# A change to a kernel

A Trainium2 kernel in raw Bass. Each change is traced through the code before it is run; then its result is given, and at the end why.

## The inputs

From the reference program:

~~~python
D_MODEL = 1024
BATCH = 1
SEQ = 256
DEPTH = 2
D_MIX = D_MODEL
SSD_INNER = D_MODEL // 2
SSD_HEAD_DIM = 64
SSD_HEADS = SSD_INNER // SSD_HEAD_DIM
SSD_GROUPS = 2
SSD_HEADS_PER_GROUP = SSD_HEADS // SSD_GROUPS
SSD_STATE = 64
SSD_CONV = 4
SSD_CHUNK = 128
SSD_CONV_DIM = SSD_INNER + 2 * SSD_GROUPS * SSD_STATE
DT_MIN = 0.001
DT_MAX = 0.1
MLA_HEADS = 4
MLA_Q_RANK = D_MODEL // 4
MLA_KV_RANK = D_MODEL // 8
MLA_NOPE = 64
MLA_ROPE = 32
MLA_V = 64
MLA_OUT = MLA_HEADS * MLA_V
MLA_SCALE = (MLA_NOPE + MLA_ROPE) ** -0.5
MLA_Q_BLOCK = 128
ROPE_THETA = 10000.0
GM_GROUPS = 4
GM_GROUP_DIM = 64
GM_WIDTH = GM_GROUPS * GM_GROUP_DIM
GM_CHUNK = 128
IN_SIZES = (SSD_INNER, SSD_INNER, SSD_GROUPS * SSD_STATE, SSD_GROUPS * SSD_STATE, SSD_HEADS,
            MLA_Q_RANK, MLA_KV_RANK, MLA_ROPE, GM_WIDTH, GM_WIDTH)
D_IN = sum(IN_SIZES)
D_FF = 2816
N_EXPERTS = 8
TOP_K = 2
DN_ALPHA = (2 * DEPTH) ** 0.25
DN_BETA = (8 * DEPTH) ** -0.25
LN_EPS = 1e-5
RMS_EPS = 1e-6
def setup_inputs(seed=0):
    out = dict(first_inputs(seed))
    for name, value in second_inputs(seed + 1).items():
        if name != "x":
            out[name + "_2"] = value
    return out
def setup_inputs(seed=0):
    import zlib
    import numpy as np
    out = dict(_drawn_inputs(seed))
    spreads = {}
    factors = {'ssd_conv_b': 3.813,
     'ssd_d': 4.956,
     'ssd_norm_w': 4.964,
     'mla_q_norm': 8.0,
     'mla_kv_norm': 8.0,
     'gm_ln_g': 8.0,
     'gm_ln_b': 8.0,
     'b_mod_2': 3.017,
     'norm_mix_2': 8.0,
     'moba_q_norm_2': 8.0,
     'moba_k_norm_2': 8.0,
     'moba_out_norm_2': 8.0,
     'diff_q_norm_2': 8.0,
     'diff_k_norm_2': 8.0,
     'diff_lambda_2': 4.617,
     'diff_subln_2': 8.0,
     'norm_ffn_2': 7.094}
    for name, (base, spread) in spreads.items():
        noise = np.random.default_rng([zlib.crc32(name.encode()), seed]).standard_normal(out[name].shape)
        drawn = base * np.exp(spread * noise) if base else spread * noise
        out[name] = __import__('jax').numpy.asarray(drawn.astype(out[name].dtype))
    for name, factor in factors.items():
        out[name] = (out[name] * factor).astype(out[name].dtype)
    return out
~~~

## The kernel

This version passes the check below. Parts that the changes do not touch are left out, as marked.

~~~python
from contextlib import ExitStack, nullcontext
import concourse.bass as bass
from concourse import mybir
F32 = mybir.dt.float32
I32 = mybir.dt.int32
F32R = mybir.dt.float32r
ALU = mybir.AluOpType
ACT = mybir.ActivationFunctionType
AXX = mybir.AxisListType.X
ALPHA = (2 * 2) ** 0.25
LAM_INIT = [0.2, 0.35550906759096926]
MLA_SCALE = 96 ** -0.5
# ... lines 13 to 29 left out
class Counting:
    def wait_ge(self, sem, value):
        return self
# ... lines 33 to 38 left out
    def If(self, cond):
        return nullcontext()
# ... lines 41 to 53 left out
        before, self.held[b] = self.held[b], key
# ... lines 55 to 58 left out
def hybrid_kernel(nc, a, out):
    ctx = ExitStack()
    with ctx:
# ... lines 62 to 66 left out
        def spaced(at=AT):
# ... lines 68 to 101 left out
        both = sb("both", [128, 16])
# ... lines 103 to 134 left out
        bank = [ctx.enter_context(nc.psum_tensor(f"bank{i}", [128, 512], F32)) for i in range(8)]
# ... lines 136 to 343 left out
        main, many, few = Signals("main"), Signals("many"), Signals("few")
# ... lines 345 to 350 left out
        signals = [*main.all(), *many.all(), *few.all(), s_acc, s_pool, *s_drain, *s_ring, s_c2, s_cst, s_x, s_pa, s_pb, s_pd,
                   s_sm, s_ang, *s_rows.values(), s_ws, s_mla, s_out, *s_bias.values()]
        counting = [True]
        def at(*name):
            if counting[0]:
                return main.act.sem, 0
            return when[name]
# ... lines 358 to 385 left out
        def tensor_program(pe):
# ... lines 387 to 952 left out
            def moe_all():
                y_free = {("moe", e): [("r", 2, t, h) if e == 0 else ("many", e - 1, "kept", t, h) for t in range(2) for h in range(2)] for e in range(8)}
                swiglu(many, [("moe", e) for e in range(8)], 3, y_free)
# ... lines 956 to 1006 left out
                        pe.wait_ge(*at("few", "uT", G))
                        for c in range(2):
                            z = slice(512 * (G % 2) + 256 * (i % 2) + 128 * c, 512 * (G % 2) + 256 * (i % 2) + 128 * c + 128)
                            for h in range(2):
                                w = slice(1024 * c + 512 * h, 1024 * c + 512 * h + 512)
                                x = product(Y[e % 2][h][:, :], uhf[:, z], ulf[:, z], wh[:, w], wl[:, w], i == 0 and c == 0, i == 10 and c == 1)
                        x.then_inc(*s.prod(("few", "down", G), ("use", "few", ("moe", e, "w2", i))))
                def scatter(e, t):
                    for h in range(2):
                        ps, z = psum("scatter", e, t, h), slice(512 * h, 512 * h + 512)
                        if t == 0:
                            pe.wait_ge(*at("few", "GT", e))
                            pe.wait_ge(*at("few", "y", e, h))
                        if e == 7:
                            x = pe.matmul(ps[:, :], GT[:, 1, 128 * t:128 * t + 128].bitcast(F32), yg[:, z], start=True, stop=True)
                            x.then_inc(*s.small(("few", "scattered", e, t, h)))
                            continue
                        pe.matmul(ps[:, :], GT[:, e % 2, 128 * t:128 * t + 128], yh[:, z], start=True, stop=False)
                        x = pe.matmul(ps[:, :], GT[:, e % 2, 128 * t:128 * t + 128], ylo[:, z], start=False, stop=True)
                        x.then_inc(*s.small(("few", "scattered", e, t, h)))
                for G in range(49):
                    e, g = divmod(G, 6)
                    if e < 8:
                        up(G, "w1")
                        up(G, "w3")
                        if g == 0:
                            places_turned(e)
                        if g in (1, 2) and e:
                            scatter(e - 1, g - 1)
                        if g in (3, 4) and e % 2 == 0:
                            for q in range(2):
                                gather(e // 2 + 1, 2 * (g - 3) + q)
                    else:
                        turn(G - 1)
                    if G:
                        down(G - 1)
                scatter(7, 0)
                scatter(7, 1)
                busy(4)
            pe.wait_ge(*at("cst"))
            pe.wait_ge(*at("c rows"))
            ps = psum("c")
            x = pe.transpose(ps[:, 0:16], prmC[0:16, :], ident[0:16, 0:16])
            x.then_inc(*main.turn(("c turned",)))
            busy(11, ps=Y[1][1])
            gemv(ON_PE[0])
            pe.wait_ge(*at("pD rows"))
            x = pe.transpose(Y[1][0][:, 0:80], prmD[0:80, :], ident[0:80, 0:80])
            x.then_inc(*main.turn(("pD turned",)))
            to_features(("h", 0), XN, [[("xn", 0, 0)], [("xn", 0, 1)]])
            busy(24, ps=Y[1][1])
            gemv(ON_PE[1])
            first_sum(0)
            busy(22, ps=Y[1][1])
            first_sum(1)
            pe.wait_ge(*at("pA rows"))
            pe.wait_ge(*at("pB rows"))
            pe.wait_ge(*at("pD"))
            pe.transpose(Y[1][0][:, 128:210], prmA[0:82, :], ident[0:82, 0:82])
            x = pe.transpose(Y[1][0][:, 256:292], prmB[0:36, :], ident[0:36, 0:36])
            x.then_inc(*main.turn(("pA turned",), ("pB turned",)))
            busy(3, ps=Y[1][1])
            mixer1(0, 0)
            summed((0, "end"))
            together(1)
            to_features(("h", 1), XN, [[("xn", 1, 0)], [("xn", 1, 1, 0)]], second_half=("xn", 1, 1, 1))
            busy(2, ("r", 0, 0, 0))
            swiglu(main, [("ffn", 0)], 1, {("ffn", 0): [("r", 0, t, h) for t in range(2) for h in range(2)]})
            summed((1, "end"))
            together(2)
            to_features(("h", 2), XN, [[("xn", 2, 0)], [("xn", 2, 1, 0)]], second_half=("xn", 2, 1, 1))
            busy(2, ("r", 1, 0, 0))
            mixer1(1, 2)
            summed((2, "end"))
            together(3)
            to_features(("h", 3), XN, [[("xn", 3, 0)], [("xn", 3, 1, 0)]], second_half=("xn", 3, 1, 1))
            busy(2, ("r", 2, 0, 0))
            router()
            gather_first(0)
            gather_first(1)
# ... lines 1087 to 1093 stand in the diff
            R.i, R.held = state[0], list(state[1])
            with pe.Else():
                moe_picked()
                for z in (few.prod, few.turn, few.small):
                    pe.wait_ge(*z.last())
            pe.drain().then_inc(*s_drain[0](("drained", 0)))
            R.held = [None] * 4
            for e in range(2):
                pe.wait_ge(*at("drained", e))
            for l in range(2):
                m = 4 + 2 * l
                if l:
                    together(m)
                else:
                    summed((m, "start"))
                    busy(14)
                    busy(14, ("ln", 4, 1, "var"))
                    busy(14, ("x", 4, 0, 1))
                to_features(("h", m), XN, [[("n", m, 0)], [("n", m, 1, 0)]], second_half=("n", m, 1, 1))
                busy(2, *([("r", 5, 0, 0)] if l else []))
                mixer2(l, m)
                summed((m, "end"))
                together(m + 1)
                to_features(("h", m + 1), XN, [[("n", m + 1, 0)], [("n", m + 1, 1, 0)]], second_half=("n", m + 1, 1, 1))
                busy(2, ("r", m, 0, 0))
                swiglu(main, [("ffn2", l)], m + 1, {("ffn2", l): [("r", m, t, h) for t in range(2) for h in range(2)]})
                summed((m + 1, "end"))
        def mla_heads(l):
            M = ("m1", l)
            return [dict(qk=[(qTm[:, h, :], kTm[:, h, :])], v=lambda t, h=h: Vtok[:, t, h, :], out=lambda t, h=h: ov1[:, t, h, :],
                         w=[(*M, nm, hp) for nm in ("qT", "kT") for hp in range(2)] if h == 0 else [], wv=[]) for h in range(4)]
        def qk(gi, h):
            return QK[64 * (h % 2):64 * (h % 2) + 64, gi, h // 2, :]
        def moba_heads(l):
            M = ("m2", l)
            return [dict(qk=[(qk(0, h), qk(1, h))], v=lambda t, h=h: VT[:, t, 64 * h:64 * h + 64], n=64, dst=YK[:, :, 64 * h:64 * h + 64],
                         w=[(*M, "group", g, h // 4) for g in range(2)] if h % 4 == 0 else [],
                         wv=[(*M, "v", h // 4)] if h % 4 == 0 else []) for h in range(8)]
        def diff_heads(l):
            M = ("m2", l)
            return [dict(qk=[(qk(2, 2 * h), qk(3, 2 * h)), (qk(2, 2 * h + 1), qk(3, 2 * h + 1))],
                         v=lambda t, h=h: VT[:, t, 512 + 128 * h:640 + 128 * h], n=128, dst=YK[:, :, 512 + 128 * h:640 + 128 * h],
                         w=[(*M, "group", g, h // 2) for g in (2, 3)] if h % 2 == 0 else [],
                         wv=[(*M, "v", 2 + h // 2)] if h % 2 == 0 else [], lam=lam[:, l:l + 1]) for h in range(4)]
        def sums_of(A, i, c):
            if A[-1] == "diff":
                return stat(4, *A, "sum", i)[:, 2 * c:2 * c + 2]
            n = 4 if A[-1] == "mla" else 8
            return stat(2 * n, *A, "sums").rearrange("p (t h) -> p t h", t=2)[:, :, i]
        def scalar_program(act):
            done, roots = [0], {}
            def high_halves(s, upto):
                while done[0] <= upto:
                    i = done[0]
                    n = where[split[i]]
                    act.wait_ge(*at("arrived", n))
                    if i >= NH:
                        j = i - NH
                        if moe0 <= j <= moe1 < i:
                            act.wait_ge(*at("drained", 0))
                        else:
                            act.wait_ge(*at("use", used_in(s, j), split[j]))
                    z = 1344 if split[i][0] == "win" and split[i][2] == 2048 else SLOT
                    act.activation(ring_hi[i % NH][:, 0:z], ring[n % NS][:, 0:z], ACT.Copy).then_inc(*s.hi(("hi", home(s, i), i)))
                    done[0] += 1
            def sd(name, ss):
                act.wait_ge(*at(*name, "var"))
                act.activation(ss, ss, ACT.Sqrt).then_inc(*main.act((*name, "sd")))
            def summed(place):
                for m, j in sums.get(place, []):
                    if j == 2:
                        for h in range(2):
                            act.wait_ge(*at("gatesum", m, h))
                            if h == 0 and m >= NG:
                                act.wait_ge(*at("r", m - NG, 1, 1))
                            ps = R2.of("gatesum", 0, h) if m == 0 else R.of("gatesum", m, h)
                            act.activation(gate[m % NG][:, 512 * h:512 * h + 512], ps[:, :], ACT.Identity, bias=(ones[:, 0:1] if m < 4 else 0.0)).then_inc(
                                *main.act(("gate", m, h), ("free", "gatesum", m, h)))
            def roots_next():
                if "roots" in roots:
                    act.wait_ge(*roots["roots"])
                act.activation(warm[:, :], ones[:, 0:1], ACT.Sqrt).then_inc(*main.act())
                roots["roots"] = main.act.last()
# ... lines 1177 to 1569 left out
            def moe_all():
                swiglu(many, *[("moe", e) for e in range(8)])
# ... lines 1572 to 1613 left out
                    if g == 1 and e:
                        results(e - 1)
                    if g == 4 and e % 2 == 0:
                        rows_of(p, 0, experts_of(p))
                    act.wait_ge(*at("few", "up", G, "w1"))
                    if G:
                        act.wait_ge(*at("few", "u", G - 1))
                    act.activation(su[:, 0:c], R.of("up", G, "w1")[:, 0:c], ACT.Silu).then_inc(*s.act(("few", "silu", G), ("free", "up", G, "w1")))
                    if G == 0:
                        act.activation(xh, XN[:, :, :], ACT.Copy).then_inc(*s.act(("few", "xh")))
                    if g == 0 and e % 2 and e < 7:
                        for half in range(2):
                            high_rows(e + 1, half)
                    if g == 1:
                        places_turned(e)
                    if g == 5 and e % 2 == 0:
                        high_rows(e + 1, 1)
                    high_halves(s, feeds(s, ("moe", e, "w3", g, 0)))
                    if g == 4 and e % 2 == 0:
                        rows_of(p, 1, experts_of(p))
                    high_halves(s, feeds(s, ("moe", e, "w3", g, halves_of(g)[-1])))
                    if g == 4 and e % 2 == 0:
                        high_rows(e + 1, 0)
                def down(G):
                    e, g = divmod(G, 6)
                    for i in results_of(g):
                        high_halves(s, feeds(s, ("moe", e, "w2", i)))
                for G in range(49):
                    if G < 48:
                        group(G)
                    else:
                        turn(G - 1)
                    if G:
                        down(G - 1)
            for r0, nm in ((0, "c"), (8, "c_2")):
                act.dma_start(prmC[r0:r0 + 8, :], a[nm].rearrange("o (k p) -> (o k) p", p=128)).then_inc(*s_c2(("c rows",)))
            def rows(tile, landed, r0, src):
                act.dma_start(tile[r0:r0 + src.shape[0], 0:src.shape[1]], src).then_inc(*landed)
            for i in range(5):
                g, b = (a["ln0_g"], a["ln0_b"]) if i == 0 else (a["post_ln_g"][(i - 1) // 2, (i - 1) % 2], a["post_ln_b"][(i - 1) // 2, (i - 1) % 2])
                rows(prmD, s_pd(), 16 * i, g.rearrange("(k p) -> k p", p=128))
                rows(prmD, s_pd(("pD rows",)), 16 * i + 8, b.rearrange("(k p) -> k p", p=128))
            act.wait_ge(*at("c turned"))
            act.activation(csil[:, :], R.of("c")[:, 0:16], ACT.Silu).then_inc(*main.act(("c silu",), ("free", "c")))
            act.wait_ge(*at("cst"))
            act.wait_ge(*at("eps"))
            layer_norm(0)
            for l in range(2):
                b0 = 18 * l
                rows(prmB, s_pb(), b0, a["norm_mix_2"][l].rearrange("(k p) -> k p", p=128))
                rows(prmB, s_pb(), b0 + 8, a["norm_ffn_2"][l].rearrange("(k p) -> k p", p=128))
                for h in range(2):
                    rows(prmB[:, 64 * h:64 * h + 64], s_pb(), b0 + 16, a["moba_out_norm_2"][l:l + 1, :])
                rows(prmB, s_pb(("pB rows",)), b0 + 17, a["diff_subln_2"][l:l + 1, :])
            summed((0, "start"))
            modulated(0)
            high_halves(main, 1)
            act.wait_ge(*at("angles"))
            for i, z in ((1, slice(544, 560)), (0, slice(576, 592))):
                x = act.activation(rp2[:, i, :, :], PT[:, z].rearrange("p (t c) -> p t c", t=2), ACT.Sin)
            x.then_inc(*main.act(("sines",)))
            act.wait_ge(*at("lambda sums"))
            act.activation(le[:, :], le[:, :], ACT.Exp).then_inc(*main.act(("lambda exp",)))
            mixer1(0, 0)
            summed((0, "end"))
            layer_norm(1)
            modulated(1)
            swiglu(main, ("ffn", 0))
            summed((1, "end"))
            layer_norm(2)
            modulated(2)
            mixer1(1, 2)
            summed((2, "end"))
            layer_norm(3)
            modulated(3)
            high_halves(main, moe0 + EARLY - 1)
            summed((3, "router"))
            act.wait_ge(*at("router margins"))
            act.activation(rv2, rv2, ACT.Exp).then_inc(*main.act(("router exp",)))
            first_rows()
# ... lines 1694 to 1700 stand in the diff
            done[0] = begun
            with act.Else():
                moe_picked()
                for z in (few.hi, few.act):
                    act.wait_ge(*z.last())
            act.drain().then_inc(*s_drain[1](("drained", 1)))
            roots_next()
            for t in range(2):
                v = stat(4, "ln", 4)[:, 2 * t + 1:2 * t + 2]
                act.wait_ge(*at("ln", 4, t, "var"))
                act.activation(v, v, ACT.Sqrt, bias=eps[:, 0:1]).then_inc(*main.act(("ln", 4, t, "sd")))
            high_halves(main, moe1 + 1)
            for l in range(2):
                m = 4 + 2 * l
                rms_rows(m, lambda t, h: ("r", 5, t, h) if l else ("x", 4, t, h))
                summed((m, "start"))
                modulated(m)
                mixer2(l, m)
                summed((m, "end"))
                rms_rows(m + 1, lambda t, h: ("r", m, t, h))
                modulated(m + 1)
                swiglu(main, ("ffn2", l))
                summed((m + 1, "end"))
        def vector_program(dve):
            vec = main.vec
            done, mods_left = [0], [key for key, _ in plan if key[0] == "mod" and key not in ON_PE]
            begins = {key[1:3]: key for key in reversed(mods_left)}
            def settled():
                dve.wait_ge(*vec.last())
            def gemv(key):
                _, m, j, p = key
                w, v = ring[where[key] % NS][:, :].rearrange("p (k c) -> p k c", k=2), sums_at(m, j)[0]
                if key == begins[m, j]:
                    dve.wait_ge(*at("bias", m, j))
                    if m == 0 and j == 0:
                        dve.wait_ge(*at("c silu"))
                dve.wait_ge(*at("arrived", where[key]))
                for k in range(2):
                    col = 2 * p + k + (0 if m < 4 else 8)
                    if key != begins[m, j] or k:
                        dve.wait_ge(*s_acc.last())
                    x = dve.scalar_tensor_tensor(v, w[:, k, :], csil[:, col:col + 1], v, ALU.mult, ALU.add)
                    x.then_inc(*s_acc(("mod used", m, j, p), ("acc", m, j)))
            def first_columns(j):
                dve.wait_ge(*at("sum", 0, j))
                ps = Y[0][j][:, 0:512:64]
                if j == 0:
                    dve.tensor_copy(cols[:, 0, 0:8], ps).then_inc(*vec(("cols", 0, 0)))
                    return
                dve.scalar_tensor_tensor(lnc[:, :], ps, 1.0, pD[:, 8:16], ALU.add, ALU.mult).then_inc(*vec())
                settled()
                dve.tensor_tensor(cols[:, 0, 0:8], cols[:, 0, 0:8], lnc[:, :], ALU.add)
                dve.scalar_tensor_tensor(cols[:, 0, 8:16], ps, 1.0, pD[:, 0:8], ALU.add, ALU.mult).then_inc(*vec(("cols", 0, 1)))
            def summed(place):
                for m, j in sums.get(place, []):
                    while ("mod", m, j, 3) in mods_left:
                        gemv(mods_left.pop(0))
                    if m == 0 and j < 2:
                        first_columns(j)
                        continue
                    if j == 2:
                        continue
                    dve.wait_ge(*at("sum", m, j))
                    columns_of(m, j, R.of("sum", m, j))
                    main.vec.when["free", "sum", m, j] = main.vec.last()
            def together(m):
                for j in range(2):
                    while ("mod", m, j, 3) in mods_left:
                        gemv(mods_left.pop(0))
                dve.wait_ge(*at("sums", m))
                for j in range(2):
                    columns_of(m, j, both[:, 8 * j:8 * j + 8])
            def columns_of(m, j, ps):
                if j == 0:
                    x = dve.tensor_copy(cols[:, m, 0:8], ps[:, 0:8])
                elif m < 4:
                    dve.wait_ge(*at("pD"))
                    dve.scalar_tensor_tensor(lnc[:, :], ps[:, 0:8], 1.0, pD[:, 16 * m + 8:16 * m + 16], ALU.add, ALU.mult).then_inc(*vec())
                    settled()
                    dve.tensor_tensor(cols[:, m, 0:8], cols[:, m, 0:8], lnc[:, :], ALU.add)
# ... lines 1781 to 1899 left out
            def swiglu(s, *keys):
                groups = [(key, g) for key in keys for g in range(6)]
                for G, (key, g) in enumerate(groups):
# ... lines 1903 to 1928 left out
                    if key[0] == "moe" and g == 0 and key[1]:
                        kept(key[1] - 1)
                result_block(s, key, 10)
                if key[0] == "moe":
                    kept(7)
# ... lines 1934 to 1937 left out
            def kept(e):
                for t in range(2):
                    for h in range(2):
                        dve.wait_ge(*at("many", "moe", e, "result", t, h) if e == 7 else at("many", "moe", e, "down", 10, t))
# ... lines 1942 to 1944 left out
                        else:
                            dve.wait_ge(*at("many", e - 1, "kept", t, h))
                            x = dve.scalar_tensor_tensor(YK[:, t, c], Y[t][h][:, :], sc, YK[:, t, c], ALU.mult, ALU.add)
                        x.then_inc(*many.vec(("many", e, "kept", t, h)))
# ... lines 1949 to 2402 left out
            def moe_all():
                layer_rows(3, YK, (0,), many)
                swiglu(many, *[("moe", e) for e in range(8)])
                for t in range(2):
                    for h in range(2):
                        residual(3, t, h, lambda t, h: YK[:, t, 512 * h:512 * h + 512], lambda t, h: [("many", 7, "kept", t, h)], many)
                        sums_spread(t, h, many)
# ... lines 2410 to 2483 left out
                        low_halves(s, feeds(s, ("moe", e, "w2", i)))
                        if after % 6 == 4 and after // 6 % 2 == 0:
                            p = after // 12 + 1
                            rows_of(p, 2 + i % 2, experts_of(p))
                def weighed(t):
                    for h in range(2):
                        c = slice(512 * h, 512 * h + 512)
                        dve.wait_ge(*at("gate", 3, h))
                        dve.wait_ge(*at("free", "scatter", 6, t, h))
                        dve.tensor_tensor(YK[:, t, c], YK[:, t, c], gate[0][:, c], ALU.mult).then_inc(*s.vec())
                        dve.wait_ge(*s.vec.last())
                        dve.scalar_tensor_tensor(YK[:, t, c], X[:, t, c], ALPHA, YK[:, t, c], ALU.mult, ALU.add).then_inc(*s.vec())
                def scatter(e, t):
                    for h in range(2):
                        c, ps = slice(512 * h, 512 * h + 512), R.of("scatter", e, t, h)
                        dve.wait_ge(*at("few", "scattered", e, t, h))
                        if e == 7:
                            x = dve.scalar_tensor_tensor(XN[:, t, c], ps[:, :], comb[:, t, e:e + 1], YK[:, t, c], ALU.mult, ALU.add)
                        elif e == 0:
                            x = dve.tensor_scalar(YK[:, t, c], ps[:, :], comb[:, t, e:e + 1], None, ALU.mult)
                        else:
                            dve.wait_ge(*at("free", "scatter", e - 1, t, h))
                            x = dve.scalar_tensor_tensor(YK[:, t, c], ps[:, :], comb[:, t, e:e + 1], YK[:, t, c], ALU.mult, ALU.add)
                        x.then_inc(*s.vec(("free", "scatter", e, t, h)))
                        if e == 7:
                            sums_spread(t, h, s)
                def last_results():
                    dve.wait_ge(*at("few", "scattered", 6, 1, 1))
                    dve.wait_ge(*at("few", "down", 47))
                    for h in range(2):
                        z = slice(512 * h, 512 * h + 512)
                        dve.tensor_tensor(yg[:, z], Y[1][h][:, :], gate[0][:, z], ALU.mult).then_inc(*s.vec(("few", "y", 7, h)))
                for G in range(49):
                    if G < 48:
                        group(G)
                    else:
                        turn(G - 1)
                    if G:
                        down(G - 1, G)
                last_results()
                scatter(7, 0)
                scatter(7, 1)
            def parameters(nm, dst, ps):
                dve.wait_ge(*at(nm + " turned"))
                dve.tensor_copy(dst[:, :], ps).then_inc(*vec((nm,)))
            for t in range(2):
                for h in range(2):
                    statistics(0, t, h, X, ("x",))
                spread(0, t)
            for t in range(2):
                normalized(0, t, X)
            for _ in range(3):
                gemv(mods_left.pop(0))
            parameters("pD", pD, Y[1][0][:, 0:80])
            for _ in range(3):
                gemv(mods_left.pop(0))
            summed((0, "start"))
            modulated(0)
            low_halves(main, 1)
            parameters("pA", pA, Y[1][0][:, 128:210])
            parameters("pB", pB, Y[1][0][:, 256:292])
            mixer1(0, 0)
            summed((0, "end"))
            boundary(0, sums_in, lambda t, h: [("Y", "wout", 0, t, h)])
            together(1)
            modulated(1)
            swiglu(main, ("ffn", 0))
            summed((1, "end"))
            boundary(1, sums_in, lambda t, h: [("main", "ffn", 0, "result", t, h)])
            together(2)
            modulated(2)
            mixer1(1, 2)
            summed((2, "end"))
            boundary(2, sums_in, lambda t, h: [("Y", "wout", 1, t, h)])
            together(3)
            modulated(3)
            router()
            summed((3, "router"))
            low_halves(main, moe0 + EARLY - 1)
            first_rows()
# ... lines 2564 to 2570 stand in the diff
            done[0] = begun
            mods_left[:], s_acc.n = summed_up
            with dve.Else():
                moe_picked()
                for z in (few.lo, few.vec):
                    dve.wait_ge(*z.last())
            experts_rows(YTr)
            dve.drain().then_inc(*s_drain[2](("drained", 2), *(("r", 3, t, h) for t in range(2) for h in range(2))))
            for l in range(2):
                m = 4 + 2 * l
                if l:
                    together(m)
                else:
                    root(4, 0)
                    scaled(4)
                    summed((m, "start"))
                modulated(m)
                mixer2(l, m)
                caught_up("ffn2", l, "w1", 0, 0)
                summed((m, "end"))
                rms_boundary(m, sums_in, lambda t, h: [("Y", "wout2", l, t, h)])
                together(m + 1)
                modulated(m + 1)
                swiglu(main, ("ffn2", l))
                summed((m + 1, "end"))
                if l == 0:
                    rms_boundary(5, sums_in, lambda t, h: [("main", "ffn2", 0, "result", t, h)])
            for t in range(2):
                for h in range(2):
                    residual(7, t, h, sums_in, lambda t, h: [("main", "ffn2", 1, "result", t, h)])
        def gpsimd_program(pool):
            def row(dst, src, landed):
                pool.dma_start(dst, src.partition_broadcast(128)).then_inc(*landed)
            def bias(m, *js):
                for j in js:
                    v, before = sums_at(m, j)
                    if before:
                        pool.wait_ge(*at("sum", *before))
                    elif m:
                        pool.wait_ge(*at("Y", "wout" if m == 2 else "wout2", 0, 1, 1))
                    landed = s_bias["own" if m not in (2, 6) or m == 2 and j == 2 else "yt" if m == 2 else "qk", j]
                    pool.memset(v, 0.0).then_inc(*s_pool())
                    pool.wait_ge(*s_pool.last())
                    src = a["ada_b"][m // 2, m % 2] if m < 4 else a["b_mod_2"][(m - 4) // 2, 3072 * (m % 2):3072 * (m % 2) + 3072]
                    pool.dma_start(v[0:1, :], src[1024 * j:1024 * j + 1024].rearrange("(o n) -> o n", o=1)).then_inc(*landed(("bias", m, j)))
            def ln_rows(i, rows, g, b):
                landed = s_rows["YK" if rows is YK else "QK" if rows is rows1 else "YT"]
                row(rows[:, 0, :], g, landed())
                row(rows[:, 1, :], b, landed(("ln rows", i)))
            def spatial_rows(l):
                row(gmr[:, 0, :], a["gm_ln_g"][l], s_ws())
                row(gmr[:, 1, :], a["gm_ln_b"][l], s_ws())
                pool.dma_start(wsr[:, :, :], a["gm_w_s"][l].rearrange("g t s -> t g s")).then_inc(*s_ws(("ws", l)))
            def latent_weights(l):
                pool.dma_start(mlaw[:, 0:768].rearrange("p (k c) -> p k c", k=2), krows(a["mla_w_qb"][l])).then_inc(*s_mla())
                pool.dma_start(mlaw[:, 768:1280], a["mla_w_kvb"][l]).then_inc(*s_mla(("mlaw", l)))
            def edges(l):
                if l:
                    pool.wait_ge(*at("sum", 2, 1))
                pool.memset(xc[:, :, 0:3], 0.0).then_inc(*s_pool(("m1", l, "edges")))
            def angles():
                ang, kk_, rr_, rc_ = (PT[:, z:z + 16].rearrange("p (t c) -> p t c", t=2) for z in (512, 528, 544, 576))
                posf = PT[:, 572:574]
                TWO_PI, MAGIC, PI = 6.283185307179586, 12582912.0, 3.1415925
                C1, C2 = 6.28125, 0.0019350051879882812
                pool.wait_ge(*at("cst"))
                pool.wait_ge(*at("angles' rows"))
                pool.tensor_copy(posf[:, :], pos[:, :]).then_inc(*s_pool())
                pool.wait_ge(*s_pool.last())
                for t in range(2):
                    x = pool.tensor_scalar(ang[:, t, :], inv2, posf[:, t:t + 1], None, ALU.mult)
                x.then_inc(*s_pool())
                pool.wait_ge(*s_pool.last())
                pool.tensor_scalar(kk_[:, :, :], ang[:, :, :], 1.0 / TWO_PI, None, ALU.mult).then_inc(*s_pool())
                pool.wait_ge(*s_pool.last())
                pool.tensor_scalar(kk_[:, :, :], kk_[:, :, :], MAGIC, None, ALU.add).then_inc(*s_pool())
                pool.wait_ge(*s_pool.last())
                pool.tensor_scalar(kk_[:, :, :], kk_[:, :, :], MAGIC, None, ALU.subtract).then_inc(*s_pool())
                for cc in (C1, C2, TWO_PI - C1 - C2):
                    pool.wait_ge(*s_pool.last())
# ... lines 2651 to 2675 left out
                    pool.tensor_tensor(lam[:, l:l + 1], le[:, 2 * l + 1:2 * l + 2], le[:, 2 * l:2 * l + 1], ALU.subtract).then_inc(*s_pool())
                    pool.wait_ge(*s_pool.last())
                    pool.tensor_scalar(lam[:, l:l + 1], lam[:, l:l + 1], -LAM_INIT[l], None, ALU.add).then_inc(*s_pool(("lambda", l)))
            def after_mixer1(l):
                M = ("m1", l)
                pool.wait_ge(*at(*M, "yT", "turned", 1))
                ln_rows(2 * l + 1, YK, a["post_ln_g"][l, 0], a["post_ln_b"][l, 0])
                pool.wait_ge(*at("Y", "wout", l, 1, 1))
                ln_rows(2 * l + 2, YTr if l else rows1, a["post_ln_g"][l, 1], a["post_ln_b"][l, 1])
            for z, v in ((0, 1e-5), (1, 1e-6)):
                x = pool.memset(eps[:, z:z + 1], v)
            x.then_inc(*s_pool(("eps",)))
            bias(0, 0, 1, 2)
            pool.wait_ge(*at("arrived", 1))
            pool.dma_start(pos[:, :], a["positions_2"][0].rearrange("(t p) -> p t", p=128), allow_slow_non_contiguous=True).then_inc(*s_ang())
            for l in range(2):
                row(dlam[:, l, :], a["diff_lambda_2"][l].rearrange("j d -> (j d)"), s_ang(("angles' rows",)))
            angles()
            pool.wait_ge(*at("arrived", where["mod", 0, 1, 3]))
            ln_rows(0, rows1, a["ln0_g"], a["ln0_b"])
            for l in range(2):
                row(small[:, l, 0:8], a["ssd_dt_bias"][l], s_sm())
                row(small[:, l, 8:16], a["ssd_a_log"][l], s_sm())
                row(small[:, l, 16:24], a["ssd_d"][l], s_sm())
                for j, nm in enumerate(("moba_q_norm_2", "moba_k_norm_2", "diff_q_norm_2", "diff_k_norm_2")):
                    row(nrm[:, l, j, :], a[nm][l], s_sm())
            pool.dma_start(rtr[:, :, :], krows(a["moe_router"][0])).then_inc(*s_sm(("small",), ("router rows",)))
            spatial_rows(0)
            latent_weights(0)
            bias(1, 0, 1)
            edges(0)
            lambdas()
            pool.wait_ge(*at("m1", 0, "kv", 1))
            latent_weights(1)
            bias(1, 2)
            for t in range(2):
                pool.wait_ge(*at("m1", 0, "gv", t))
            pool.wait_ge(*at("m1", 0, "ws turned"))
            spatial_rows(1)
            after_mixer1(0)
            pool.wait_ge(*at("h", 1, 1))
            bias(4, 0, 1)
            bias(2, 0, 1, 2)
            bias(3, 0, 1, 2)
            edges(1)
            after_mixer1(1)
            bias(4, 2)
            bias(5, 0, 1, 2)
            pool.wait_ge(*at("h", 5, 1))
            bias(6, 0, 1, 2)
            bias(7, 0, 1, 2)
        def sync_program(sp):
            def load(s, n):
                key, parts = plan[n]
                if n >= NS:
                    old = plan[n - NS][0]
                    if old[0] == "mod":
                        sp.wait_ge(*at("mod used", *old[1:]))
                    else:
                        sp.wait_ge(*at(*use_of(s, old)))
                for view, src in parts:
                    sp.dma_start(view(ring[n % NS]), src).then_inc(*s_ring[n % NS](("arrived", n)))
            first, last = where["moe", 0, "w1", 0, 0] + NS, where["moe", 7, "w2", 10] + NS
            sp.dma_start(cst[:, :], a["cst"]).then_inc(*s_cst(("cst",)))
            sp.dma_start(X[:, :, :], a["x"][0].rearrange("(t p) n -> p t n", p=128)).then_inc(*s_x(("x",)))
            for n in range(NS):
                load(main, n)
            def rows(tile, landed, r0, src):
                sp.dma_start(tile[r0:r0 + src.shape[0], 0:src.shape[1]], src).then_inc(*landed)
            for l in range(2):
                b0 = 41 * l
                for j in range(4):
                    rows(prmA, s_pa(), b0 + 6 * j, a["ssd_conv_w"][l, j].rearrange("(k p) -> k p", p=128))
                rows(prmA, s_pa(), b0 + 24, a["ssd_conv_b"][l].rearrange("(k p) -> k p", p=128))
                rows(prmA, s_pa(), b0 + 30, a["ssd_norm_w"][l].rearrange("(k p) -> k p", p=128))
                rows(prmA, s_pa(), b0 + 34, a["mla_q_norm"][l].rearrange("(k p) -> k p", p=128))
                rows(prmA, s_pa(), b0 + 36, a["mla_kv_norm"][l].rearrange("(k p) -> k p", p=128))
                rows(prmA, s_pa(("pA rows",)), b0 + 37, a["gm_b_s"][l])
            for n in range(NS, first):
                load(main, n)
# ... lines 2756 to 2762 stand in the diff
                z.n = n
            with sp.Else():
                for n in range(first, last + 1):
                    load(few, n)
            for n in range(last + 1, len(plan)):
                load(main, n)
            for t in range(2):
                for h in range(2):
                    c = slice(512 * h, 512 * h + 512)
                    sp.wait_ge(*at("r", 7, t, h))
                    sp.dma_start(out[0, 128 * t:128 * t + 128, c], X[:, t, c]).then_inc(*s_out(("out", t, h)))
            sp.wait_ge(*s_out.last())
        counted = Counting()
        vector_program(counted)
        tensor_program(counted)
        scalar_program(counted)
        gpsimd_program(counted)
        sync_program(counted)
        for z in signals:
            z.n = 0
        counting[0] = False
        blk = ctx.enter_context(nc.Block())
        @blk.sync
        def _(e):
            sync_program(nc.sync)
        @blk.gpsimd
        def _(e):
            gpsimd_program(nc.gpsimd)
        @blk.scalar
        def _(e):
            scalar_program(nc.scalar)
        @blk.vector
        def _(e):
            vector_program(nc.vector)
        @blk.tensor
        def _(e):
            tensor_program(nc.tensor)
_INS = ["x", "c", "ln0_g", "ln0_b", "ada_w", "ada_b", "post_ln_g", "post_ln_b", "w_in", "ssd_conv_w", "ssd_conv_b",
        "ssd_dt_bias", "ssd_a_log", "ssd_d", "ssd_norm_w", "mla_q_norm", "mla_w_qb", "mla_kv_norm", "mla_w_kvb",
        "gm_ln_g", "gm_ln_b", "gm_w_s", "gm_b_s", "w_out", "ffn_w1", "ffn_w3", "ffn_w2", "moe_router", "moe_w1",
        "moe_w3", "moe_w2", "c_2", "positions_2", "w_mod_2", "b_mod_2", "norm_mix_2", "w_in_2", "moba_q_norm_2",
        "moba_k_norm_2", "moba_out_norm_2", "diff_q_norm_2", "diff_k_norm_2", "diff_lambda_2", "diff_subln_2",
        "w_out_2", "norm_ffn_2", "w_gate_2", "w_up_2", "w_down_2"]
def _constants():
    import numpy as np
    c = np.zeros((128, C_ALL), np.float32)
    i, j = np.arange(128)[:, None], np.arange(128)[None, :]
    c[:, C_ID:C_ID + 128] = i == j
    c[:, C_TRI:C_TRI + 128] = i <= j
    diag = np.where(j <= i, 0.0, NEG)
    c[:, C_MASK:C_MASK + 128] = diag
    c[:, C_MASK + 256:C_MASK + 384] = diag
    c[:, C_SM:C_SM + 128] = np.where(i <= j, 0.0, NEG)
    c[:, C_IOTA:C_IOTA + 128] = j
    inv = (np.float32(10000.0) ** (-np.arange(0, 32, 2, dtype=np.float32) / np.float32(32))).astype(np.float32)
    for t in range(2):
        ang = ((np.arange(128, dtype=np.float32) + 128 * t)[:, None] * inv[None, :]).astype(np.float32)
        c[:, C_ROPE + 32 * t:C_ROPE + 32 * t + 16] = np.cos(ang)
        c[:, C_ROPE + 32 * t + 16:C_ROPE + 32 * t + 32] = np.sin(ang)
    c[:, C_INV:C_INV + 8] = (np.float32(500000.0) ** (-np.arange(0, 16, 2, dtype=np.float32) / np.float32(16))).astype(np.float32)[None, :]
    c[:, C_ONE:C_ONE + 128] = 1.0
    return c
def kernel(**inputs):
    import numpy as _np
    import concourse.bacc as _bacc
    from concourse import mybir as _mybir
    from concourse.bass_utils import run_bass_kernel_spmd as _run
    nc = _bacc.Bacc("TRN2", target_bir_lowering=False, num_devices=1)
    arrays, args = {}, {}
    for name in _INS + ["cst"]:
        v = _np.ascontiguousarray(inputs[name]) if name != "cst" else _constants()
        arrays[f"in_{name}_dram"] = v
        args[name] = nc.dram_tensor(f"in_{name}_dram", v.shape, _mybir.dt.from_np(v.dtype), kind="ExternalInput").ap()
    out = nc.dram_tensor("out_0_dram", (1, 256, 1024), _mybir.dt.float32, kind="ExternalOutput").ap()
    hybrid_kernel(nc, args, out)
    r = _run(nc, [arrays], core_ids=[0])
    return r.results[0]["out_0_dram"]
~~~

## The check

Each version is built for the chip and then run in the instruction-level simulator with its race detector on. The run must end, and the outputs must be finite and agree with the reference within bounds. A version can fail by a data race, a semaphore race, a deadlock, NaN or inf, wrong values, a read of memory that it has not written, or a refusal by the build. The simulator fills memory that was never written with NaN and refuses most reads of bytes that still belong to an earlier tile.

## Change 1, to the kernel above

~~~diff
--- before.py
+++ after.py
@@ -1087,7 +1087,7 @@
             pe.wait_ge(*at("flag"))
             n = pe.value_load(flag[0:1, 0:1], min_val=0, max_val=256)
             state = R.i, list(R.held)
-            with pe.If(n > 128):
+            with pe.If(n > 1):
                 moe_all()
                 for z in (many.prod, many.turn, many.small):
                     pe.wait_ge(*z.last())
@@ -1694,7 +1694,7 @@
             act.wait_ge(*at("flag"))
             n = act.value_load(flag[0:1, 0:1], min_val=0, max_val=256)
             begun = done[0]
-            with act.If(n > 128):
+            with act.If(n > 1):
                 moe_all()
                 for z in (many.hi, many.act):
                     act.wait_ge(*z.last())
@@ -2564,7 +2564,7 @@
             settled()
             n = dve.value_load(flag[0:1, 0:1], min_val=0, max_val=256)
             begun, summed_up = done[0], (list(mods_left), s_acc.n)
-            with dve.If(n > 128):
+            with dve.If(n > 1):
                 moe_all()
                 for z in (many.lo, many.vec):
                     dve.wait_ge(*z.last())
@@ -2756,7 +2756,7 @@
             sp.wait_ge(*at("flag"))
             v = sp.value_load(flag[0:1, 0:1], min_val=0, max_val=256)
             counts = [z.n for z in s_ring]
-            with sp.If(v > 128):
+            with sp.If(v > 1):
                 for n in range(first, last + 1):
                     load(many, n)
             for z, n in zip(s_ring, counts):
~~~

### Trace

1. The hunks, in order.
   - Tensor program: `with pe.If(n > 128)` becomes `n > 1`. It selects `moe_all()` on the `many` signals, the Y and R banks and the ring halves, instead of `moe_picked()` on `few`.
   - Scalar program: same constant. It touches `many.hi`, `many.act` and `done[0]`.
   - Vector program: same constant. It touches `many.lo`, `many.vec`, YK, `mods_left` and `s_acc`.
   - Sync program: same constant on `v`. It selects `load(many, n)` or `load(few, n)`, on ring slots and `s_ring`.

2. Can the engines choose differently? The four tests read one word, `flag[0:1, 0:1]`, with the same bounds 0 to 256. The three printed in full as waits (tensor, scalar, sync) come after `at("flag")`, and the vector's read comes after `settled()`. For 0 or 1 all take Else, for 2 to 256 all take If. The Pool program has no branch. All agree for any flag value.

3. Which branch runs now? The flag's producer is left out. The picked path turns `GT[..., 128*t:128*t+128]` and gathers experts' rows, and the old limit is 128, so the flag reads as the largest number of rows for one expert. With 256 rows and TOP_K = 2 there are 512 picks over 8 experts, so the largest count is at least 64. Flags of 64 to 128 move from Else to If; larger ones took If already.

4. Does `moe_all` need more than 128 rows to be right? It runs `swiglu(many, ...)` over all eight experts with t in 0 and 1, which is every row. Vector `kept` does `scalar_tensor_tensor(YK, Y[t][h], sc, YK, mult, add)` and then `residual(3, ...)`. Nothing printed indexes by the count. The definition of `sc` is left out; a row weight that is zero for an unchosen expert makes the dense sum equal to the picked one. The threshold is a capacity limit for the picked path, so lowering it is the safe direction.

5. Do PSUM reuses hold in the dense path? Tensor's `y_free` for expert 0 names `("r", 2, t, h)`, and for e it names `("many", e-1, "kept", t, h)`. Vector increments exactly those names after reading `Y[t][h]`. For e = 1 the writer waits for kept 0, for e = 4 for kept 3, for e = 7 for kept 6. `kept(e)` waits on `"down", 10, t`, or on `"result", t, h` for e = 7. The last kept precedes `residual(3, ...)`, whose dependency names `("many", 7, "kept", t, h)`.

6. Do semaphore counts after the branch fit the dense path? Build-time numbering ends with Else. `many` and `few` are separate `Signals`. Sync restores `z.n` from `counts` and loads the same range `first` to `last`, one set of parts per entry, so `s_ring` ends equal. Vector restores `mods_left` and `s_acc.n`, so gemv increments in both branches start equal. They end equal if both branches pop the same keys; the popping lines inside the branches are left out. Scalar and vector restore `done[0]`; `high_halves(main, moe1 + 1)` then needs both branches to end at one index, and both have to feed all of expert 7's w2 pieces.

7. Can a later wait name a semaphore that only `few` raises? Printed `main` code waits on `drained`, `("r", 3, t, h)` issued through `dve.drain()`, and `main` names. Scalar's ring reuse has `if moe0 <= j <= moe1 < i: act.wait_ge(*at("drained", 0))`, which is independent of the branch. Sync's `load(main, n)` starts at `last + 1`, so old is `last + 1 - NS`, one past the final w2 piece and no expert piece.

8. Is the work finished at the join? Tensor waits `many.prod, many.turn, many.small`, scalar `many.hi, many.act`, vector `many.lo, many.vec`, each on `z.last()`. A drain with an increment follows on each. The Trainium skill's PSUM page says an increment on a drain fires once the engine is idle. Tensor resets `R.held = [None] * 4` and waits on `drained` 0 to 1 (its own and the scalar's); `("r", 3)` stands on the vector's drain.

9. Do prefetched pieces fit? Scalar and vector both prepare `moe0 + EARLY - 1` on `main` before the branch, and both branches start from that saved index. `first_rows()` is also done before it; its results are unused by the dense path. Its buffers are left out, though `moe_all` had to tolerate them for counts above 128 too.

10. Is anything new for the build? Both bodies were already emitted, and only a compare immediate changed. No space or operand changes.

11. Weighing: no fault is found. The riskiest new access is the accumulation in YK and Y under `many`, closed by the `kept` waits; the join is closed by the `z.last()` waits and `drained`. The remaining doubt is the unprinted part of a path that ordinary counts may not have exercised. The forecast is a pass.

Verdict before the run: it passes the check (chance of passing: 86 in 100).

### Result

The version failed with a data race.

~~~text
PsumBankConflict: PSUM bank conflict (core 0): PE WRITE(bank0) and the earlier DVE READ(bank0) both use PSUM bank 0, partitions 0-31, and nothing orders them: the earlier instruction is DVE instruction #1072 and engine PE is only synchronized with DVE instructions through #1071.
Prior Instruction I-8261 : DVE TensorScalarPtr wait:S[s_many_vec]>=185 out=[dt.float32@YK_set:[[2048, 128], [1, 512]]] in=[dt.float32@bank0_set:[[512, 128], [1, 512]], dt.float32@comb_set+7:[[16, 128], [1, 1]], dt.float32@YK_set:[[2048, 128], [1, 512]]] op0=AluOpType.mult reverse0=False op1=AluOpType.add reverse1=False apply_transpose=False is_tensor_scalar_addr=False is_scalar_tensor_tensor=True is_tensor_tensor_scan=False negate_second_output=False  update:S[s_many_vec]++1
Current Instruction I-29333 :  PE Matmult wait:S[s_drain_act]>=1 out=[dt.float32@bank0_set:[[512, 128], [1, 128]]] in=[dt.float32@cst_set:[[1096, 128], [1, 128]], dt.float32@cst_set+968:[[1096, 128], [1, 128]]] start_tensor_calc=True stop_tensor_calc=True tile_size=(128, 128) tile_position=(0, 0) 
~~~

## Trying a fix

DVE #1072 is the prior instruction: it reads bank0, comb+7 and YK, the operands of `kept(7)` for t = 0, h = 0. The current PE matmul overwrites bank0 after waiting `S[s_drain_act]>=1`, so it stands past the join, likely in `busy(14)`. `y_free` protects expert e's banks with the kept reads of e - 1 only; no ninth expert waits for `kept(7)`. PE then waits for its own signals and `drained` 0 and 1, never for the vector engine, hence ordering through #1071 only. Changing `with pe.If(n > 128)` to `n > 1`, with its three siblings, newly runs this branch. PE needs the last kept increment before leaving it. A wait inside the If suffices; waiting for `drained` 2 would also hold the picked path, which orders its Y reads itself.

~~~diff
--- before.py
+++ after.py
@@ -1092,4 +1092,5 @@
                 for z in (many.prod, many.turn, many.small):
                     pe.wait_ge(*z.last())
+                pe.wait_ge(*at("many", 7, "kept", 1, 1))
             R.i, R.held = state[0], list(state[1])
             with pe.Else():
~~~

The increment for t = 1, h = 1 is the last of the four kept reads on one vector semaphore, so it orders all of them before PE leaves the branch. Expert 7's results are already issued, so the wait should not deadlock, and it adds no increment to any count. The remaining risk is another conflict in the dense path that this one hid, since much of that path and its join is left out. Chance of passing: 77 in 100.

The patched version passed the check.

The run confirms that one wait on the last kept increment closes the conflict and that no second fault shows; the patched version was not run on a chip. The patch cures the fault. It gives up the overlap of the tensor engine's first matmuls after the join with the vector engine's last kept reads. That the picked path "orders its Y reads itself" rests partly on left-out lines: the tensor engine's wait `at("few", "y", e, h)` is printed for every expert, but the vector line that raises it is printed only for expert 7, whose results lie in `Y[1]`.

## Why change 1 failed

The rule comes from the message and the Trainium skill's PSUM page: two engines on one bank and quadrant must be ordered by a semaphore. A chip can be harmed: a `PSUM_COLLISION` with wrong reads, or expert 7's result overwritten before it is read. That is not run. Before the change the flag evidently took Else, where the tensor engine waits `at("few", "y", e, h)` before each scatter.

The trace in hindsight. Step 8 went wrong. It wrote that the tensor engine "waits on `drained` 0 to 1 (its own and the scalar's)" and that `("r", 3)` stands on the vector's drain, then took the join as complete. It never asked which PSUM reads of the vector were still open, or which matmul came next.

Step 5 had the other half: "for e = 7 for kept 6". It followed kept 7 only to `residual(3, ...)`, a vector reader, and not to the next tensor writer. Step 11 then called the accesses to YK and Y closed by the `kept` waits, though no tensor wait named kept 7 until the patched version added one. It also named `z.last()` and `drained` as closing the join, though each engine's `z.last()` covers its own signals.

The printed code showed the missing wait, though the body of `busy` is left out and only the message shows that the next matmul writes bank 0: `for e in range(2): pe.wait_ge(*at("drained", e))`, `s_drain[2](("drained", 2), ...)`, and `busy(14)` with no release of Y named.

Step 3 saw that flags of 64 to 128 change branch, but step 9 leaned on the dense path already having to work above 128, although the check may never have run it. Step 4 made the same mistake when it called lowering the threshold the safe direction: it judged the values of the dense path and not its ordering. The counts in steps 6 and 7 are not contradicted by the runs.

To carry over. When a changed threshold sends the run down another branch, treat that branch as untested. At its join, list each engine's last accesses to every PSUM bank, and find the wait, direct or through a third engine, that orders each before another engine's next access to the same bank and quadrant; a wait on an engine's own last product is not one.
